# A change to a kernel

A Trainium2 kernel in Tile. Each change is traced through the code before it is run; then its result is given, and at the end why.

## The inputs

From the reference program:

~~~python
D_MODEL = 1024
BATCH = 1
SEQ = 256
DEPTH = 2
HEAD_DIM = 64
ATTN_SCALE = HEAD_DIM ** -0.5
ROPE_THETA = 10000.0
Q_BLOCK = 128
NEG_INF = -1e30
NORM_EPS = 1e-6
A_HEADS = D_MODEL // (4 * HEAD_DIM)
A_KV_HEADS = max(1, A_HEADS // 2)
A_WINDOW = 128
B_HEADS = D_MODEL // (4 * HEAD_DIM)
B_KV_HEADS = 1
CMP_STRIDE = 16
CMP_LEN = 2 * CMP_STRIDE
CMP_HIDDEN = 4 * HEAD_DIM
SLC_LEN = 64
SLC_TOPK = 16
NSA_WINDOW = 512
SLC_FORCED_SCORE = 1e9
C_HEAD_DIM = 128
C_HEADS = D_MODEL // (2 * C_HEAD_DIM)
CONV_WIDTH = 4
GDN_CHUNK = 64
D_FF_RAW = -(-8 * D_MODEL // 3)
D_FF = -(-D_FF_RAW // 256) * 256
A_Q = A_HEADS * HEAD_DIM
A_KV = A_KV_HEADS * HEAD_DIM
B_Q = B_HEADS * HEAD_DIM
B_KV = B_KV_HEADS * HEAD_DIM
B_GATES = 3 * B_HEADS
C_QK = C_HEADS * C_HEAD_DIM
MIX_WIDTH = A_Q + B_Q + C_QK
IN_SPLITS = (A_Q, A_KV, A_KV, B_Q, B_KV, B_KV, B_KV, B_KV, B_KV, B_KV, B_GATES, 3 * C_QK, C_QK, C_HEADS, C_HEADS)
IN_WIDTH = sum(IN_SPLITS)
DEPTH_2 = 1
N_MEM = 256
CHUNK = 128
def setup_inputs(seed=0):
    out = dict(first_inputs(seed))
    for name, value in second_inputs(seed + 1).items():
        if name != "x":
            out[name + "_2"] = value
    return out
def setup_inputs(seed=0):
    import zlib
    import numpy as np
    out = dict(_drawn_inputs(seed))
    spreads = {}
    factors = {'ada_b': 2.738,
     'attn_sinks': 8.0,
     'cmp_k_w1': 3.826,
     'cmp_k_w2': 3.483,
     'cmp_pe_k': 8.0,
     'cmp_pe_v': 4.766,
     'gdn_A_log': 3.168,
     'ffn1_norm_2': 5.863,
     'mix_norm_2': 2.848,
     'sgu_ln_g_2': 8.0,
     'sgu_ln_b_2': 8.0,
     'out_norm_a_2': 5.605,
     'out_norm_b_2': 5.472,
     'cross_norm_2': 8.0,
     'mem_norm_2': 8.0,
     'ffn2_norm_2': 8.0,
     'final_norm_2': 2.754}
    for name, (base, spread) in spreads.items():
        noise = np.random.default_rng([zlib.crc32(name.encode()), seed]).standard_normal(out[name].shape)
        drawn = base * np.exp(spread * noise) if base else spread * noise
        out[name] = jnp.asarray(drawn.astype(out[name].dtype))
    for name, factor in factors.items():
        out[name] = (out[name] * factor).astype(out[name].dtype)
    return out
~~~

## The kernel

This version passes the check below. Parts that the changes do not touch are left out, as marked.

~~~python
import math
from collections import OrderedDict
import numpy as np
import concourse.bass as bass
import concourse.tile as tile
from concourse import mybir
F32 = mybir.dt.float32
F32R = mybir.dt.float32r
I32 = mybir.dt.int32
AF = mybir.ActivationFunctionType
OP = mybir.AluOpType
AX = mybir.AxisListType
PSUM = bass.MemoryType.PSUM
D = 1024
S = 256
L = 2
FF = 2816
NF = FF // 128
EPS = 1e-6
LN_EPS = 1e-5
NEG = -1e30
CHUNK_COLS = 1104
A_HEAD_ORDER = (0, 2, 1, 3)
# ... lines 24 to 42 left out
WIN = _win_groups()
def _plan():
# ... lines 45 to 50 left out
        for g, cols in WIN.items():
# ... lines 52 to 79 left out
    out = OrderedDict()
    off = 0
    for k, spec in p.items():
        n = 1024 if spec is None or isinstance(spec, int) else sum(len(s[2]) * len(s[3]) for s in spec)
        out[k] = (off, n, spec)
        off += 128 * n
    return out, off
PLAN, WBIG = _plan()
def _pack_weights(inputs):
    big = np.empty(WBIG, np.float32)
    for k, (off, n, spec) in PLAN.items():
        dst = big[off:off + 128 * n].reshape(128, n)
        if isinstance(spec, int):
            dst[:] = inputs["ada_w"][k[1]][:, 128 * spec:128 * spec + 128].T
            continue
        if spec is None:
            _, l, j = k
            for half, name in enumerate(("cmp_k_w1", "cmp_v_w1")):
                w = inputs[name][l].reshape(32, 64, 256)[4 * j:4 * j + 4]
                dst[64 * half:64 * half + 64] = w.transpose(1, 0, 2).reshape(64, n)
            continue
        o = 0
        for name, l, kcs, cols in spec:
            w = inputs[name][l]
            c0, c1 = cols[0], cols[-1] + 1
            cs = slice(c0, c1) if cols == list(range(c0, c1)) else cols
            for kc in kcs:
                dst[:, o:o + len(cols)] = w[128 * kc:128 * kc + 128, cs]
                o += len(cols)
    return big
class _Cols:
    def __init__(self):
        self.at, self.n = {}, 0
    def add(self, name, n):
        self.at[name] = (self.n, n)
        self.n += n
COLS = _Cols()
for _l in range(L):
    for _n, _c in (("norm_mix", 8), ("norm_ffn", 8), ("ada_b", 48), ("conv", 48), ("gdn_norm", 1),
                   ("pe", 32), ("w2k", 256), ("w2v", 128)):
        COLS.add((_n, _l), _c)
for _n in ("ffn1_norm_2", "mix_norm_2", "out_norm", "cross_norm_2", "mem_norm_2", "ffn2_norm_2", "fin1", "fin2", "sgu_b"):
    COLS.add(_n, 8)
ROWS = _Cols()
for _l in range(L):
    for _n in ("sink", "A_log", "dt"):
        ROWS.add((_n, _l), 4)
ROWS_N = ROWS.n
CONST = _Cols()
for _n, _c in (("ident", 128), ("upper", 128), ("after", 128), ("one", 128), ("ropec", 128), ("ropes", 128),
               ("caus1", 256), ("band1", 256), ("cmpm", 32), ("cmpv", 32), ("sel", 32),
               ("lev", 128), ("levt", 7 * 128), ("dil1", 256), ("freq", 8)):
    CONST.add(_n, _c)
def _consts():
    out = np.zeros((128, CONST.n), np.float32)
    def put(name, a):
        o, n = CONST.at[name]
        out[:, o:o + n] = np.asarray(a, np.float32).reshape(128, n)
    p = np.arange(128)
    r, c = p[:, None], p[None, :]
    put("ident", r == c)
    put("upper", r <= c)
    put("after", r > c)
    put("one", np.ones((128, 128)))
    inv = (np.float32(1.0) / (np.float32(10000.0) ** (np.arange(0, 64, 2, dtype=np.float32) / np.float32(64)))).astype(np.float32)
    cc, ss = np.zeros((128, 2, 64)), np.zeros((128, 2, 64))
    for t in range(2):
        ang = ((t * 128 + p).astype(np.float32)[:, None] * inv[None, :]).astype(np.float32).astype(np.float64)
        cc[:, t] = np.concatenate([np.cos(ang), np.cos(ang)], 1)
        ss[:, t] = np.concatenate([-np.sin(ang), np.sin(ang)], 1)
    put("ropec", cc)
    put("ropes", ss)
    m = np.where(c <= r, 0.0, NEG)
    put("caus1", np.concatenate([np.zeros((128, 128)), m], 1))
# ... lines 154 to 165 left out
    for i in range(7):
        b = 1 << i
        off = (r // (2 * b) == c // (2 * b)) & (r // b % 2 == 0) & (c // b % 2 == 1)
        if i == 0:
            put("lev", -1.0 * off)
        levt[:, i] = -1.0 * off.T
    put("levt", levt)
    def dil(dist):
        n = ((dist >= 0) & (dist <= 128)).astype(int)
        n = n + ((dist >= 0) & (dist % 4 == 0)) + ((dist >= 0) & (dist % 16 == 0))
        return np.where(n > 0, np.log(np.maximum(n, 1)), NEG)
# ... lines 177 to 180 left out
def _pack(inputs):
    i = inputs
    cols = np.zeros((128, COLS.n), np.float32)
    def put(name, a):
        o, n = COLS.at[name]
        cols[:, o:o + n] = a.reshape(128, n)
# ... lines 187 to 222 left out
MARKS = None
def drain(a):
    for _ in a:
        pass
def merge(a, b):
    live = [a, b]
    while live:
        for g in list(live):
            if next(g, live) is live:
                live.remove(g)
class Net:
    def __init__(self, tc, ins, out):
        self.tc, self.nc, self.ins, self.out = tc, tc.nc, ins, out
        self.uid = 0
        self.pre = {}
    def xk(self, m):
        return self.x[:, m]
    def x2(self, b):
        return self.x[:, 2 * b:2 * b + 2].rearrange("p a t -> p (a t)")
    def name(self, n):
        self.uid += 1
        return f"{n}_{self.uid}"
    def halt(self, stop):
        self.n_done = getattr(self, "n_done", 0) + 1
        return self.n_done >= stop
    def mark(self, l):
        if MARKS is not None:
            MARKS.append((self.nc.next_id(), l))
    def bank(self, tag, bufs):
        return self.psum.tile([128, 512], F32, tag=self.name("pst"), name=self.name("ps" + tag))
    def ps(self):
        return self.bank("b", 4)
    def pi(self):
        return self.bank("i", 2)
    def pw(self):
        return self.bank("w", 2)
    def slot(self, n, width, dt, tag, bufs):
        nm = self.name(n)
        return self.work.tile([128, width], dt, tag=nm, name=nm)
    def g4(self, n="g4"):
        return self.slot(n, 1024, F32, "s4", self.n4)
    def g2(self, n="g2", dt=F32):
        return self.slot(n, 512, dt, "s2", self.n2)
    def c2(self, n="c2"):
        return self.slot(n, 512, F32, "c2", self.nc2)
    def g1(self, n="g1", dt=F32):
        nm = self.name(n)
        return self.common.tile([128, 256], dt, tag=nm, name=nm)
    def col(self, w, n="col", bufs=2):
        nm = self.name(n)
        return self.common.tile([128, w], F32, name=nm, tag=nm)
    def cc(self, name):
        o, n = CONST.at[name]
        return self.consts[:, o:o + n]
    def pc(self, name):
        o, n = COLS.at[name]
        return self.colt[:, o:o + n]
    def pr(self, name):
        o, n = ROWS.at[name]
        return self.rowt[:, o:o + n]
    def fetch(self, key, tag="raw", bufs=5):
        off, n, _ = PLAN[key]
        cols = CHUNK_COLS if tag == "raw" else 1024
        raw = self.raw.tile([128, cols], F32, tag=tag, name=self.name("raw"), bufs=bufs)
        w = self.ins["wbig"]
        self.nc.sync.dma_start(raw[:, :n], bass.AP(tensor=w.tensor, offset=w.offset + off, ap=[[n, 128], [1, n]]))
        return raw[:, :n]
    def ahead(self, keys):
        for k in keys:
            self.pre[k] = self.weight(k)
    def weight(self, key):
        if key in self.pre:
            return self.pre.pop(key)
        r = self.fetch(key)
        n = PLAN[key][1]
        hi = self.hl.tile([128, CHUNK_COLS], F32R, tag="hi", name=self.name("hi"))
        lo = self.hl.tile([128, CHUNK_COLS], F32R, tag="lo", name=self.name("lo"))
        self.nc.scalar.activation(hi[:, :n], r, AF.Copy)
        self.nc.vector.tensor_tensor(lo[:, :n], r, hi[:, :n].bitcast(F32), op=OP.subtract)
        return hi[:, :n], lo[:, :n]
    def mm(self, out, lhsT, rhs, start=True, stop=True):
        self.nc.tensor.matmul(out, lhsT, rhs, start=start, stop=stop)
    def mm3(self, out, l, r, start, stop):
        self.mm(out, l[0], r[0], start, False)
        self.mm(out, l[0], r[1], False, False)
        self.mm(out, l[1], r[0], False, stop)
    def tr(self, out, in_):
        self.nc.tensor.transpose(out, in_, self.cc("ident"))
    def b3(self, a, n):
        return a[:, None, :].to_broadcast([128, n, a.shape[1]])
    def bc(self, a, n):
        return a[:, :, None].to_broadcast([128, a.shape[1], n])
    def rstd(self, dst, src, n, scale, eps):
        self.nc.vector.tensor_scalar(dst, src, scale, eps, op0=OP.mult, op1=OP.add)
        self.nc.gpsimd.tensor_tensor(dst, dst, self.mhalf[:, :n], op=OP.pow)
    def row_rstd(self, halves, outs):
        n = len(halves)
        ss, r = self.col(2, "ss"), self.col(1, "rs")
        for i, (a, o) in enumerate(zip(halves, outs)):
            self.nc.scalar.activation(o, a, AF.Square, accum_out=ss[:, i:i + 1])
        if n == 2:
            self.nc.vector.tensor_tensor(ss[:, 0:1], ss[:, 0:1], ss[:, 1:2], op=OP.add)
        self.rstd(r, ss[:, 0:1], 1, 1.0 / (512 * n), EPS)
        return r
    def normed(self, halves, outs):
        r = self.row_rstd(halves, outs)
        for a, o in zip(halves, outs):
            self.nc.vector.tensor_scalar(o, a, r, None, op0=OP.mult)
    def split(self, src, hi, lo):
        self.nc.scalar.activation(hi, src, AF.Copy)
        self.nc.vector.tensor_tensor(lo, src, hi.bitcast(F32), op=OP.subtract)
    def to_hT(self, xn, scale, hi, lo, kcs):
        nc = self.nc
        banks = [self.ps() for _ in range(len(kcs) // 2)]
        for t in range(2):
            for i, kc in enumerate(kcs):
                o = (i % 2) * 256 + t * 128
                c = kc % 4 * 128
                self.tr(banks[i // 2][:, o:o + 128], xn[t][kc // 4][:, c:c + 128])
        for i, kc in enumerate(kcs):
            p, s = banks[i // 2][:, (i % 2) * 256:(i % 2) * 256 + 256], scale[:, kc:kc + 1]
            nc.scalar.activation(hi(kc), p, AF.Copy, scale=s)
            nc.vector.scalar_tensor_tensor(lo(kc), p, s, hi(kc).bitcast(F32), op0=OP.mult, op1=OP.subtract)
    def square(self, b, gain=None):
        sq = self.c2("sq2")
        if gain is None:
            self.nc.scalar.activation(sq, self.x2(b), AF.Square)
        else:
            for j in range(2):
                m = 2 * b + j
                self.nc.scalar.activation(sq[:, j * 256:j * 256 + 256], self.xk(m), AF.Square, scale=gain[:, m:m + 1])
        if b == 3:
            return [sq[:, :256], sq[:, 256:]]
        s = self.g1("sqs")
        self.nc.vector.tensor_tensor(s, sq[:, :256], sq[:, 256:], op=OP.add)
        return [s]
    def sums(self, sq):
        p = self.pi()
        for i, s in enumerate(sq):
            for t in range(2):
                self.mm(p[:, t:t + 1], s[:, t * 128:t * 128 + 128], self.cc("one")[:, 0:1], i == 0 and t == 0,
                        i == len(sq) - 1 and t == 1)
        return p[:, :2]
    def spread(self, r):
        p = self.pi()
        for t in range(2):
            self.mm(p[:, t * 128:t * 128 + 128], r[:, t:t + 1].to_broadcast([128, 128]), self.cc("ident"))
        return p[:, :256]
    def token_rstd(self, sq):
        r = self.col(2, "trs")
        self.rstd(r, self.sums(sq), 2, 1.0 / D, EPS)
        return r
    def norm_block(self, m, R, scale, shift, hi, lo):
        v, act = self.nc.vector, self.nc.scalar
        t = self.g1("hv")
        v.scalar_tensor_tensor(t, self.xk(m), scale[:, m:m + 1], R, op0=OP.mult, op1=OP.mult)
        if shift is None:
            self.split(t, hi(m), lo(m))
        else:
            b = shift[:, m:m + 1]
            act.activation(hi(m), t, AF.Identity, bias=b)
            v.scalar_tensor_tensor(lo(m), t, b, hi(m).bitcast(F32), op0=OP.add, op1=OP.subtract)
    def scaled(self, m, scale, hi, lo):
        s = scale[:, m:m + 1]
        self.nc.scalar.activation(hi(m), self.xk(m), AF.Copy, scale=s)
        self.nc.vector.scalar_tensor_tensor(lo(m), self.xk(m), s, hi(m).bitcast(F32), op0=OP.mult, op1=OP.subtract)
    def new_hT(self):
        t = [self.hpool.tile([128, 8, 256], F32R, tag=n, name=self.name(n)) for n in ("hhi", "hlo")]
        return [lambda kc, a=a: a[:, kc] for a in t]
    def pairs(self, n=4):
        t = [[self.common.tile([128, 512], F32R, tag="oT", name=self.name("oT"), bufs=8) for _ in range(2)] for _ in range(n)]
        return [lambda kc, w=w: t[kc // 2][w][:, (kc % 2) * 256:(kc % 2) * 256 + 256] for w in range(2)], t
    def norm_hT(self, sq, scale, shift=None, dst=None):
        self.mark("norm")
        hi, lo = dst or self.new_hT()
        R = self.spread(self.token_rstd(sq))
        for m in range(8):
            self.norm_block(m, R, scale, shift, hi, lo)
        return hi, lo
    def ws(self, keys, hT, turns=False):
        p = self.pw()
        n = len(keys)
        w = [[a.rearrange("p (k c) -> p k c", k=8) for a in self.weight(key)] for key in keys] if turns else None
        order = [(j, kc) for kc in range(8) for j in range(n)] if turns else [(j, kc) for j in range(n) for kc in range(8)]
        for j, kc in order:
            if not turns and kc == 0:
                w = {j: [a.rearrange("p (k c) -> p k c", k=8) for a in self.weight(keys[j])]}
            o = p[:, j * 256:j * 256 + 256]
            if turns:
                first, last = (j, kc) == order[0], (j, kc) == order[-1]
            else:
                first, last = kc == 0, kc == 7
            self.mm3(o, (w[j][0][:, kc], w[j][1][:, kc]), (hT[0](kc), hT[1](kc)), first, last)
        return p
    def tok(self, keys, hT, outs):
        n = 8 // len(keys)
        for i, key in enumerate(keys):
            wh, wl = (a.rearrange("p (k c) -> p k c", k=n) for a in self.weight(key))
            for t in range(2):
                ts = slice(t * 128, t * 128 + 128)
                for k in range(n):
                    kc = n * i + k
                    self.mm3(outs[t], (hT[0](kc)[:, ts], hT[1](kc)[:, ts]), (wh[:, k], wl[:, k]), kc == 0, kc == 7)
    def accs(self):
        return [self.ps() for _ in range(4)]
    def into(self, accs, m, l, w, first, last):
        o = accs[m // 2][:, (m % 2) * 256:(m % 2) * 256 + 256]
        ms = slice(m * 128, m * 128 + 128)
        self.mm3(o, (w[0][:, ms], w[1][:, ms]), l, first and m % 2 == 0, last and m % 2 == 1)
    def rows(self, accs, t, l, w, first, last):
        ts = slice(t * 128, t * 128 + 128)
        for h in range(2):
            hs = slice(h * 512, h * 512 + 512)
            self.mm3(accs[t][h], (l[0][:, ts], l[1][:, ts]), (w[0][:, hs], w[1][:, hs]), first, last)
    def project(self, name, l, oT, accs, after=(), late=2):
        key = lambda j: (name, l, j) if l is not None else (name, j)
        self.mark("proj")
        for j in range(8 - late):
# ... lines 441 to 443 left out
        ws = [self.weight(key(j)) for j in range(8 - late, 8)]
        self.ahead(after)
        for b in range(4):
            for i, w in enumerate(ws):
                j = 8 - late + i
                for m in (2 * b, 2 * b + 1):
                    self.into(accs, m, (oT[0](j), oT[1](j)), w, False, j == 7)
    def setup(self):
        nc, ins = self.nc, self.ins
        self.mark("pre")
        self.consts = self.fix.tile([128, CONST.n], F32, name="constt")
        self.colt = self.fix.tile([128, COLS.n], F32, name="colt")
        self.rowt = self.fix.tile([128, ROWS_N], F32, name="rowt")
        self.x = self.fix.tile([128, 8, S], F32, name="xres")
        self.mhalf = self.fix.tile([128, 8], F32, name="mhalf")
        self.crow = self.fix.tile([128, D], F32, name="crow")
        nc.scalar.dma_start(self.colt, ins["cols"])
        nc.scalar.dma_start(self.consts[:, :128], ins["consts"][:, :128])
        nc.vector.memset(self.mhalf, -0.5)
        r = ins["c"]
        nc.scalar.dma_start(self.crow, bass.AP(tensor=r.tensor, offset=r.offset, ap=[[0, 128], [1, D]]))
        nc.scalar.activation(self.crow, self.crow, AF.Silu)
        self.mod = {}
    def setup2(self):
        nc, ins = self.nc, self.ins
        nc.scalar.dma_start(self.consts[:, 128:], ins["consts"][:, 128:])
        r = ins["rows"]
        nc.scalar.dma_start(self.rowt, bass.AP(tensor=r.tensor, offset=r.offset, ap=[[0, 128], [1, ROWS_N]]))
    def ada(self, l, js):
        nc = self.nc
        self.mark("ada")
        if l not in self.mod:
            self.mod[l] = self.fix.tile([128, 48], F32, name=f"mod{l}")
        m = self.mod[l]
        for j in js:
            w = self.fetch(("ada", l, j), "side", 2)
            self.nc.vector.tensor_tensor_reduce(w, w, self.crow, 1.0, 0.0, OP.mult, OP.add, m[:, j:j + 1])
    def ada_bias(self, l, j0, j1):
        m = self.mod[l][:, j0:j1]
        self.nc.vector.tensor_tensor(m, m, self.pc(("ada_b", l))[:, j0:j1], op=OP.add)
    def mod_scale(self, l, norm, which):
        s = self.col(8, "msc")
        self.nc.vector.scalar_tensor_tensor(s, self.mod[l][:, 8 * which:8 * which + 8], 1.0, self.pc((norm, l)),
                                            op0=OP.add, op1=OP.mult)
        return s
    def residual(self, accs, gate=None, factor=None, scale=None, gain=None):
        v = self.nc.vector
        self.mark("resid")
        hT = self.new_hT() if scale is not None else None
        out, out2 = [], []
        for b in range(4):
            if gate is not None:
                for m in (2 * b, 2 * b + 1):
                    a = accs[b][:, (m % 2) * 256:(m % 2) * 256 + 256]
                    v.scalar_tensor_tensor(self.xk(m), a, gate[:, m:m + 1], self.xk(m), op0=OP.mult, op1=OP.add)
            elif factor is not None:
                v.scalar_tensor_tensor(self.x2(b), accs[b], factor, self.x2(b), op0=OP.mult, op1=OP.add)
            else:
                v.tensor_tensor(self.x2(b), accs[b], self.x2(b), op=OP.add)
            if scale is not None:
                for m in (2 * b, 2 * b + 1):
                    self.scaled(m, scale, *hT)
            else:
                out += self.square(b)
        if scale is not None:
            for b in range(4):
                out += self.square(b)
                if gain is not None:
                    out2 += self.square(b, gain)
        res = [out] + ([out2] if gain is not None else [])
        return (res, hT) if scale is not None else out
    def spread_sb(self, r):
        R = self.common.tile([128, 256], F32, tag="R", name=self.name("R"), bufs=1)
        self.nc.scalar.activation(R, self.spread(r), AF.Copy)
        return R
    def ffn(self, b, hT, side=None, R=None, after=()):
        nc = self.nc
        self.mark("ffn")
        accs = self.accs()
        p = self.ws([("gate", b, 0), ("up", b, 0)], hT, True)
        late = []
        for f in range(NF):
            a, hi, lo = self.g1("fa"), self.g1("fhi", F32R), self.g1("flo", F32R)
            if R is not None:
                s = self.c2("gu")
# ... lines 529 to 550 left out
        return accs
    def sigmoid_cols(self, dst, src):
        nc = self.nc
        nc.scalar.activation(dst, src, AF.Exp, scale=-1.0)
        nc.vector.tensor_scalar(dst, dst, 1.0, None, op0=OP.add)
        nc.vector.reciprocal(dst, dst)
    def softplus_cols(self, dst, y, n):
        v = self.nc.vector
        a, s, s2, q = (self.col(n, f"sp{i}") for i in range(4))
# ... lines 560 to 571 left out
        v.scalar_tensor_tensor(dst, y, 0.0, q, op0=OP.max, op1=OP.add)
    def mixer(self, l, hT, after=()):
# ... lines 574 to 576 left out
        vt = self.work.tile([128, 2, 276], F32, tag="vt", name=self.name("vt"))
# ... lines 578 to 609 left out
        G = []
# ... lines 611 to 622 left out
        hi, oT = self.pairs()
        self.attention(l, hT, vt, gates, kcf, vcmp, oT)
        accs = self.accs()
# ... lines 626 to 643 left out
    def head(self, l, hT, g, i, w, dT, eg, egr, beta):
# ... lines 645 to 649 left out
        qkv = self.work.tile([128, 3, 256], F32, tag="qkv", name=self.name("qkv"))
# ... lines 651 to 663 left out
        sq = self.c2("sq")
# ... lines 665 to 703 left out
    def inverse(self, w):
# ... lines 705 to 709 left out
        N, X, E = w["N"], self.c2("X"), self.c2("E")
        v.tensor_tensor(u4(X), u4(N), self.b3(self.cc("lev"), 4), op=OP.mult)
        v.tensor_tensor(u4(X), u4(X), self.b3(self.cc("ident"), 4), op=OP.add)
# ... lines 713 to 782 left out
    def compress(self, l, hT, out):
# ... lines 784 to 815 left out
        hT1, hv, kcf, vcmp = (self.work.tile([128] + s, F32, tag=n, name=self.name(n)) for n, s in
# ... lines 817 to 833 left out
    def masked(self, out, src, mask, mx):
        self.nc.vector.tensor_tensor_reduce(out, src, mask, 1.0, -3.0e38, OP.add, OP.max, mx)
    def attention(self, l, hT, vt, gates, kcf, vcmp, oT):
# ... lines 837 to 839 left out
        C = cc("ropec").rearrange("p (t d) -> p t d", t=2)
# ... lines 841 to 862 left out
        def fm(srcs, scale, n):
            p = self.ps()
            for j, s in enumerate(srcs):
                for t in range(2):
                    self.tr(p[:, j * 256 + t * 128:j * 256 + t * 128 + 128], s(t))
            o = self.g2(n)
            act.activation(o, p, AF.Copy, scale=scale)
            return o.rearrange("p (j t) -> p j t", j=2)
# ... lines 871 to 891 left out
        sc = self.work.tile([128, 2, 4, 16], F32, tag="sc", name=self.name("sc"))
        pc = self.work.tile([128, 2, 4, 32], F32, tag="pcm", name=self.name("pcm"))
# ... lines 894 to 916 left out
        PA = []
# ... lines 918 to 966 left out
        PB = {}
        for t in range(2):
            nk = 128 * (t + 1)
            mask = cc("caus1")[:, 128:] if t == 0 else cc("caus1")
            for heads in ((0, 2), (1, 3)) if t == 0 else ((0,), (1,), (2,), (3,)):
                n = 2 * len(heads)
                p = self.ps()
# ... lines 974 to 993 left out
        for h in range(4):
            if h % 2 == 0:
# ... lines 996 to 1000 left out
                k1 = self.g2("k1Tb")
                act.activation(k1, p, AF.Copy)
            p = self.ps()
            for br in range(2):
                for t in range(2):
                    o = br * 256 + t * 128
                    self.tr(p[:, o:o + 128], PB[t, h, br][:, 0:128])
            k0 = self.g2("k0Tb")
            act.activation(k0, p, AF.Copy)
            rows = slice(64 * (h % 2), 64 * (h % 2) + 64)
            oc = (h // 2) * 256
            self.mm(po[rows, oc:oc + 256], vcmp[:, h], pcT, True, False)
            for br in range(2):
                vs = slice(128 + 64 * br, 192 + 64 * br)
                self.mm(po[rows, oc:oc + 256], vt[:, 0, vs], k0[:, br * 256:br * 256 + 256], False, False)
                o = (2 * (h % 2) + br) * 128
                self.mm(po[rows, oc + 128:oc + 256], vt[:, 1, vs], k1[:, o:o + 128], False, br == 1)
        self.split(po, *oT[1])
    def row_bcast(self, name, n, off=0):
        r = self.ins[name]
        t = self.g2("row")
        self.nc.scalar.dma_start(t[:, :n], bass.AP(tensor=r.tensor, offset=r.offset + off, ap=[[0, 128], [1, n]]))
        return t
    def mem_load(self):
        for b in range(4):
            self.nc.sync.dma_start(self.x[:, 2 * b:2 * b + 2], self.ins["mem"][:, 2 * b:2 * b + 2])
    def mem_kv(self):
        nc = self.nc
        self.memk = self.dram.tile([128, 2048], F32, name="memk")
        self.memv = self.dram.tile([128, 2048], F32, name="memv")
        mT, _ = self.pairs()
        self.norm_hT([s for b in range(4) for s in self.square(b)], self.pc("mem_norm_2"), dst=mT)
        for b in range(4):
            self.nc.scalar.dma_start(self.x[:, 2 * b:2 * b + 2], self.ins["x"][:, 2 * b:2 * b + 2])
        self.mark("mem")
        for j in range(4):
            p = self.ws([("wk", 2 * j), ("wk", 2 * j + 1)], mT, j == 0)
            k = self.g2("memk")
            nc.scalar.activation(k, p, AF.Copy)
            nc.sync.dma_start(self.memk[:, 512 * j:512 * j + 512], k)
        accs = [[self.ps() for _ in range(2)] for _ in range(2)]
        for j in range(8):
            w = self.weight(("wv", j))
            for t in range(2):
                self.rows(accs, t, (mT[0](j), mT[1](j)), w, j == 0, j == 7)
        for t in range(2):
            for h in range(2):
                k = self.g2("memv")
                nc.scalar.activation(k, accs[t][h], AF.Copy)
                o = t * 1024 + h * 512
                nc.sync.dma_start(self.memv[:, o:o + 512], k)
    def angles(self):
        nc = self.nc
        v = nc.vector
        self.mark("angles")
        pi = self.work.tile([128, 2], I32, tag="posi", name="posi")
        nc.scalar.dma_start(pi, self.ins["pos"])
        pf, ang = self.col(2, "pf"), self.col(16, "ang")
        v.tensor_copy(pf, pi)
        v.tensor_tensor(ang.rearrange("p (t f) -> p t f", t=2), self.b3(self.cc("freq"), 2), self.bc(pf, 8), op=OP.mult)
        c1 = 6.28125
        c2 = float((np.array([2 * math.pi - c1], np.float32).view(np.uint32) & np.uint32(0xFFFFF000)).view(np.float32)[0])
        c3 = 2 * math.pi - c1 - c2
        out = []
        for shift in (0.25, 0.0):
            n, r = self.col(16, "rn"), self.col(16, "rr2")
            magic = 12582912.0
            v.tensor_scalar(n, ang, 1.0 / (2 * math.pi), shift, op0=OP.mult, op1=OP.add)
            v.tensor_scalar(n, n, magic, None, op0=OP.add)
            v.tensor_scalar(n, n, magic, None, op0=OP.subtract)
            for c in (c1, c2, c3):
                v.scalar_tensor_tensor(r, n, -c, ang if c == c1 else r, op0=OP.mult, op1=OP.add)
            if shift:
                v.tensor_scalar(r, r, math.pi / 2, None, op0=OP.add)
            v.tensor_scalar(r, r, 3.1415925, -3.1415925, op0=OP.min, op1=OP.max)
            nc.scalar.activation(r, r, AF.Sin)
            out.append(r.rearrange("p (t f) -> p t f", t=2))
        return out
    def mixer2(self, hT, r, cs, sn, after=()):
        nc, cc = self.nc, self.cc
        v, act = nc.vector, nc.scalar
        self.mark("2.gelu")
        lng, lnb = self.row_bcast("lng", 512), self.row_bcast("lnb", 512)
        wsg = self.g4("wsg")
        nc.scalar.dma_start(wsg.rearrange("p (g i) -> p g i", g=8), self.ins["sguw"])
        w8 = wsg.rearrange("p (g i) -> p g i", g=8)
        v.tensor_tensor(w8, w8, self.b3(cc("upper"), 8), op=OP.mult)
        def proj(n):
            ps = [self.pw() for _ in range(2)]
            self.tok([("win2", n, h) for h in range(4)], hT, ps)
            return ps
        vg, u = self.g4("vg"), self.g4("u")
        pv = proj(1)
        for t in range(2):
            x = vg[:, t * 512:t * 512 + 512]
            act.activation(x, pv[t], AF.Gelu, scale=r[:, t:t + 1])
            xg = x.rearrange("p (g c) -> p g c", g=8)
            mu, var = self.col(8, "mu"), self.col(8, "var")
            v.tensor_reduce(mu, xg, op=OP.add, axis=AX.X)
            v.tensor_scalar(mu, mu, 1.0 / 64, None, op0=OP.mult)
            v.tensor_tensor(xg, xg, self.bc(mu, 64), op=OP.subtract)
            sq = self.g2("vsq")
            act.activation(sq, x, AF.Square)
            v.tensor_reduce(var, sq.rearrange("p (g c) -> p g c", g=8), op=OP.add, axis=AX.X)
            self.rstd(var, var, 8, 1.0 / 64, LN_EPS)
# ... lines 1106 to 1111 left out
        yT, _ = self.pairs()
# ... lines 1113 to 1116 left out
        for g in range(8):
            o = pm[g // 4][:, (g % 4) * 128:(g % 4) * 128 + 128]
            self.mm(o.rearrange("p (n c) -> p n c", n=2), w8[:, g], vt[:, :, g])
        sb = self.pc("sgu_b")
        for t in range(2):
            mx = self.g2("mixed")
# ... lines 1123 to 1130 left out
        for which in range(2):
            ps = proj(2 + which)
            x = self.g4("qk2")
            for t in range(2):
                act.activation(x[:, t * 512:t * 512 + 512], ps[t], AF.Copy, scale=r[:, t:t + 1])
            for t in range(2):
                h8 = x[:, t * 512:t * 512 + 512].rearrange("p (h d) -> p h d", h=8)
                x1, x2 = h8[:, :, 0:8], h8[:, :, 8:16]
                tm = [self.work.tile([128, 8, 8], F32, tag="rot2", name=self.name("rot2")) for _ in range(4)]
                cb, sb2 = (self.b3(a[:, t], 8) for a in (cs, sn))
                v.tensor_tensor(tm[0], x1, cb, op=OP.mult)
                v.tensor_tensor(tm[1], x2, sb2, op=OP.mult)
# ... lines 1143 to 1158 left out
        for t in range(2):
            act.activation(va[:, t * 512:t * 512 + 512], ps[t], AF.Copy, scale=r[:, t:t + 1])
        self.mark("2.dil")
        P = {}
        sums = [self.col(8, "sums2") for _ in range(2)]
        for t in range(2):
            nk = 128 * (t + 1)
            mask = cc("dil1")[:, 128:] if t == 0 else cc("dil1")
            hb = 4 // (t + 1)
            for b in range(8 // hb):
# ... lines 1169 to 1181 left out
                for kb in range(t + 1):
# ... lines 1183 to 1185 left out
                    pt = self.g2("pt2")
                    act.activation(pt[:, :hb * 128], p[:, :hb * 128], AF.Copy)
                    for i in range(hb):
                        P[t, heads[i], kb] = pt[:, i * 128:i * 128 + 128]
            p = self.pi()
            for h in range(8):
                for kb in range(t + 1):
# ... lines 1193 to 1196 left out
            v.tensor_tensor(yb.rearrange("p (h e) -> p h e", h=8), p.rearrange("p (h e) -> p h e", h=8),
                            self.bc(sums[t], 64), op=OP.mult)
            self.normed([yb], [y[t][:, 512:]])
        y = [[a[:, :512], a[:, 512:]] for a in y]
        self.to_hT(y, self.pc("out_norm"), yT[0], yT[1], range(0, 4))
        self.to_hT(y, self.pc("out_norm"), yT[0], yT[1], range(4, 8))
        accs = self.accs()
        self.project("wout2", None, yT, accs, after)
        return accs
    def cross(self, hT, r, after=()):
        nc = self.nc
        v, act = nc.vector, nc.scalar
        self.mark("cross")
        memk, memv = [self.g2("mk") for _ in range(4)], [self.g4("mv") for _ in range(2)]
        for h in range(4):
            nc.scalar.dma_start(memk[h], self.memk[:, 512 * h:512 * h + 512])
        for t in range(2):
            nc.scalar.dma_start(memv[t], self.memv[:, 1024 * t:1024 * t + 1024])
        oh, oT = self.pairs()
        for h in range(4):
            p = self.ws([("wq", 2 * h), ("wq", 2 * h + 1)], hT, h == 0)
            q = self.g2("xq")
            act.activation(q, p, AF.Copy, scale=1.0 / 16)
            p = self.ps()
            for t in range(2):
                for c in range(2):
                    self.mm(p[:, t * 256:t * 256 + 256], q[:, c * 256 + t * 128:c * 256 + t * 128 + 128],
                            memk[h][:, c * 256:c * 256 + 256], c == 0, c == 1)
            s = self.g2("xs")
            mx, sm = self.col(2, "xm"), self.col(2, "xsm")
            pv = p.rearrange("p (t k) -> p t k", t=2)
            v.tensor_reduce(mx, pv, op=OP.max, axis=AX.X)
            v.scalar_tensor_tensor(mx, mx, -1.0, r, op0=OP.mult, op1=OP.mult)
# ... lines 1230 to 1240 left out
            pt = self.g2("xpt")
            act.activation(pt, p, AF.Copy)
            p = self.ps()
            for e in range(2):
                for kb in range(2):
                    self.mm(p[:, e * 256:e * 256 + 256], memv[kb][:, h * 256 + e * 128:h * 256 + e * 128 + 128],
                            pt[:, kb * 256:kb * 256 + 256], kb == 0, kb == 1)
            self.split(p, *oT[h])
        accs = self.accs()
        self.project("wo", None, oh, accs, after)
        return accs
    def run(self, ctx, stop=99):
        from contextlib import ExitStack
        tc, nc = self.tc, self.nc
        pool = lambda n, b, c=ctx, **k: c.enter_context(tc.tile_pool(name=n, bufs=b, **k))
# ... lines 1256 to 1259 left out
        self.hpool = pool("hT", 1)
        self.dram = pool("dram", 1, space=bass.MemoryType.DRAM)
        self.psum = pool("psum", None, space=PSUM)
        self.n1 = 8
        self.pools = [self.fix, self.common, self.raw, self.hl, self.hpool]
        self.setup()
        def finish(unused=None):
            for t in range(2):
                for k in range(2):
                    p = self.ps()
                    for j in range(4):
                        self.tr(p[:, j * 128:j * 128 + 128], self.xk(4 * k + j)[:, t * 128:t * 128 + 128])
                    o = self.c2("out")
                    nc.scalar.activation(o, p, AF.Copy)
                    nc.sync.dma_start(self.out[t * 128:t * 128 + 128, k * 512:k * 512 + 512], o)
        with ExitStack() as c1:
            self.work = pool("work1", None, c1)
            self.pools.append(self.work)
            self.nc2, self.n2 = 17, 13
            self.mem_load()
            self.setup2()
            self.ada(0, range(0, 16))
            self.ada_bias(0, 0, 16)
            self.mem_kv()
            sq = [s for b in range(4) for s in self.square(b)]
            first = lambda b: [("gate", b, 0), ("up", b, 0)]
            for l in range(L):
                hT = self.norm_hT(sq, self.mod_scale(l, "norm_mix", 1), self.mod[l][:, 0:8])
                sq = self.residual(self.mixer(l, hT, first(l)), gate=self.mod[l][:, 16:24])
                if self.halt(stop): return finish()
                hT = self.norm_hT(sq, self.mod_scale(l, "norm_ffn", 4), self.mod[l][:, 24:32])
                def side(f):
                    if l == 0:
                        js = [(0, 40 + f)] if f < 8 else [(1, j) for j in range(48) if j * 14 // 48 == f - 8]
                        for q, j in js:
                            self.ada(q, [j])
                accs = self.ffn(l, hT, side, after=[("win", 1, "tok", i) for i in range(2)] if l == 0 else first(2))
                if l == 0:
                    self.ada_bias(0, 40, 48)
                    self.ada_bias(1, 0, 48)
                    sq = self.residual(accs, gate=self.mod[l][:, 40:48])
                if self.halt(stop): return finish(self.residual(accs, gate=self.mod[l][:, 40:48]) if l else None)
            g12 = self.col(8, "g12", 1)
            nc.vector.tensor_tensor(g12, self.pc("fin1"), self.pc("ffn1_norm_2"), op=OP.mult)
            sq, hT = self.residual(accs, gate=self.mod[1][:, 40:48], scale=g12, gain=self.pc("fin1"))
        with ExitStack() as c2:
            self.work = pool("work2", None, c2)
            self.pools.append(self.work)
            self.n4, self.n2, self.nc2 = 8, 9, 4
            self.mark("norm")
            v = nc.vector
            r = self.token_rstd(sq[0])
            r2 = self.col(2, "r2")
            v.tensor_tensor(r2, r, r, op=OP.mult)
            v.tensor_tensor(r2, self.sums(sq[1]), r2, op=OP.mult)
            self.rstd(r2, r2, 2, 1.0 / D, EPS)
            v.tensor_tensor(r2, r2, r, op=OP.mult)
            R2 = self.spread_sb(r2)
            R = self.spread(r)
            for m in range(8):
                v.scalar_tensor_tensor(self.xk(m), self.xk(m), self.pc("fin1")[:, m:m + 1], R, op0=OP.mult, op1=OP.mult)
            cs, sn = self.angles()
            accs = self.ffn(2, hT, R=R2, after=[("win2", 1, h) for h in range(2)])
            (sq,), hT = self.residual(accs, factor=0.5, scale=self.pc("mix_norm_2"))
            if self.halt(stop): return finish()
            accs = self.mixer2(hT, self.token_rstd(sq), cs, sn, [("wq", 0), ("wq", 1)])
            (sq,), hT = self.residual(accs, scale=self.pc("cross_norm_2"))
            if self.halt(stop): return finish()
            accs = self.cross(hT, self.token_rstd(sq), first(3))
            (sq,), hT = self.residual(accs, scale=self.pc("ffn2_norm_2"))
            if self.halt(stop): return finish()
            R = self.spread_sb(self.token_rstd(sq))
            diag = self.g4("diag").rearrange("p (m c) -> p m c", m=8)
            for m in range(8):
                v.tensor_scalar(diag[:, m], self.cc("ident"), self.pc("fin2")[:, m:m + 1], None, op0=OP.mult)
            sq = self.residual(self.ffn(3, hT, R=R), factor=0.5)
            if self.halt(stop): return finish()
            self.mark("fin")
            banks = {(t, k): (self.pw() if k else self.ps()) for t in range(2) for k in range(2)}
            for k in range(2):
                for j in range(4):
# ... lines 1341 to 1343 left out
            for t in range(2):
                for k in range(2):
# ... lines 1346 to 1350 left out
                    nc.sync.dma_start(self.out[t * 128:t * 128 + 128, k * 512:k * 512 + 512], o)
def build(tc, ins, out, stop=99):
    from contextlib import ExitStack
    with ExitStack() as ctx:
        net = Net(tc, ins, out)
        net.run(ctx, stop)
_OUT = (1, S, D)
def kernel(**inputs):
# ... lines 1359 to 1362 left out
    arrays, ins = {}, {}
    for name, a in packed.items():
        arrays[f"in_{name}_dram"] = a
        ins[name] = nc.dram_tensor(f"in_{name}_dram", a.shape, mybir.dt.from_np(a.dtype), kind="ExternalInput").ap()
    out = nc.dram_tensor("out_0_dram", (S, D), F32, kind="ExternalOutput").ap()
# ... lines 1368 to 1372 left out
~~~

## The check

Each version is built for the chip and then run in the instruction-level simulator with its race detector on. The run must end, and the outputs must be finite and agree with the reference within bounds. A version can fail by a data race, a semaphore race, a deadlock, NaN or inf, wrong values, a read of memory that it has not written, or a refusal by the build. The simulator fills memory that was never written with NaN and refuses most reads of bytes that still belong to an earlier tile. Tile gives a tile its slot at its first write; tiles of one tag take their slots in the order in which the code first writes them, while other ready work may be reordered; a deadlock over slots is found when the kernel is built.

## Change 1, to the kernel above

~~~diff
--- before.py
+++ after.py
@@ -343,10 +343,10 @@
             p, s = banks[i // 2][:, (i % 2) * 256:(i % 2) * 256 + 256], scale[:, kc:kc + 1]
             nc.scalar.activation(hi(kc), p, AF.Copy, scale=s)
             nc.vector.scalar_tensor_tensor(lo(kc), p, s, hi(kc).bitcast(F32), op0=OP.mult, op1=OP.subtract)
-    def square(self, b, gain=None):
+    def square(self, b, gain=None, x=None):
         sq = self.c2("sq2")
         if gain is None:
-            self.nc.scalar.activation(sq, self.x2(b), AF.Square)
+            self.nc.scalar.activation(sq, self.x2(b) if x is None else x, AF.Square)
         else:
             for j in range(2):
                 m = 2 * b + j
@@ -382,10 +382,11 @@
             b = shift[:, m:m + 1]
             act.activation(hi(m), t, AF.Identity, bias=b)
             v.scalar_tensor_tensor(lo(m), t, b, hi(m).bitcast(F32), op0=OP.add, op1=OP.subtract)
-    def scaled(self, m, scale, hi, lo):
+    def scaled(self, m, scale, hi, lo, x=None):
         s = scale[:, m:m + 1]
-        self.nc.scalar.activation(hi(m), self.xk(m), AF.Copy, scale=s)
-        self.nc.vector.scalar_tensor_tensor(lo(m), self.xk(m), s, hi(m).bitcast(F32), op0=OP.mult, op1=OP.subtract)
+        x = self.xk(m) if x is None else x
+        self.nc.scalar.activation(hi(m), x, AF.Copy, scale=s)
+        self.nc.vector.scalar_tensor_tensor(lo(m), x, s, hi(m).bitcast(F32), op0=OP.mult, op1=OP.subtract)
     def new_hT(self):
         t = [self.hpool.tile([128, 8, 256], F32R, tag=n, name=self.name(n)) for n in ("hhi", "hlo")]
         return [lambda kc, a=a: a[:, kc] for a in t]
@@ -457,18 +458,18 @@
         self.x = self.fix.tile([128, 8, S], F32, name="xres")
         self.mhalf = self.fix.tile([128, 8], F32, name="mhalf")
         self.crow = self.fix.tile([128, D], F32, name="crow")
-        nc.scalar.dma_start(self.colt, ins["cols"])
-        nc.scalar.dma_start(self.consts[:, :128], ins["consts"][:, :128])
+        nc.sync.dma_start(self.colt, ins["cols"])
+        nc.sync.dma_start(self.consts[:, :128], ins["consts"][:, :128])
         nc.vector.memset(self.mhalf, -0.5)
         r = ins["c"]
-        nc.scalar.dma_start(self.crow, bass.AP(tensor=r.tensor, offset=r.offset, ap=[[0, 128], [1, D]]))
+        nc.sync.dma_start(self.crow, bass.AP(tensor=r.tensor, offset=r.offset, ap=[[0, 128], [1, D]]))
         nc.scalar.activation(self.crow, self.crow, AF.Silu)
         self.mod = {}
     def setup2(self):
         nc, ins = self.nc, self.ins
-        nc.scalar.dma_start(self.consts[:, 128:], ins["consts"][:, 128:])
+        nc.sync.dma_start(self.consts[:, 128:], ins["consts"][:, 128:])
         r = ins["rows"]
-        nc.scalar.dma_start(self.rowt, bass.AP(tensor=r.tensor, offset=r.offset, ap=[[0, 128], [1, ROWS_N]]))
+        nc.sync.dma_start(self.rowt, bass.AP(tensor=r.tensor, offset=r.offset, ap=[[0, 128], [1, ROWS_N]]))
     def ada(self, l, js):
         nc = self.nc
         self.mark("ada")
@@ -1019,24 +1020,29 @@
     def row_bcast(self, name, n, off=0):
         r = self.ins[name]
         t = self.g2("row")
-        self.nc.scalar.dma_start(t[:, :n], bass.AP(tensor=r.tensor, offset=r.offset + off, ap=[[0, 128], [1, n]]))
+        self.nc.sync.dma_start(t[:, :n], bass.AP(tensor=r.tensor, offset=r.offset + off, ap=[[0, 128], [1, n]]))
         return t
     def mem_load(self):
+        self.mem = [self.c2("mem") for _ in range(4)]
         for b in range(4):
-            self.nc.sync.dma_start(self.x[:, 2 * b:2 * b + 2], self.ins["mem"][:, 2 * b:2 * b + 2])
+            self.nc.sync.dma_start(self.mem[b].rearrange("p (a t) -> p a t", a=2), self.ins["mem"][:, 2 * b:2 * b + 2])
     def mem_kv(self):
         nc = self.nc
         self.memk = self.dram.tile([128, 2048], F32, name="memk")
         self.memv = self.dram.tile([128, 2048], F32, name="memv")
         mT, _ = self.pairs()
-        self.norm_hT([s for b in range(4) for s in self.square(b)], self.pc("mem_norm_2"), dst=mT)
+        for m in range(8):
+            self.scaled(m, self.pc("mem_norm_2"), *mT, x=self.mem[m // 2][:, (m % 2) * 256:(m % 2) * 256 + 256])
+        r = self.token_rstd([s for b in range(4) for s in self.square(b, x=self.mem[b])])
+        R = self.spread_sb(r)
         for b in range(4):
-            self.nc.scalar.dma_start(self.x[:, 2 * b:2 * b + 2], self.ins["x"][:, 2 * b:2 * b + 2])
+            nc.sync.dma_start(self.x[:, 2 * b:2 * b + 2], self.ins["x"][:, 2 * b:2 * b + 2])
         self.mark("mem")
         for j in range(4):
             p = self.ws([("wk", 2 * j), ("wk", 2 * j + 1)], mT, j == 0)
             k = self.g2("memk")
-            nc.scalar.activation(k, p, AF.Copy)
+            nc.vector.tensor_tensor(k.rearrange("p (a t) -> p a t", a=2), p.rearrange("p (a t) -> p a t", a=2),
+                                    self.b3(R, 2), op=OP.mult)
             nc.sync.dma_start(self.memk[:, 512 * j:512 * j + 512], k)
         accs = [[self.ps() for _ in range(2)] for _ in range(2)]
         for j in range(8):
@@ -1046,7 +1052,7 @@
         for t in range(2):
             for h in range(2):
                 k = self.g2("memv")
-                nc.scalar.activation(k, accs[t][h], AF.Copy)
+                nc.scalar.activation(k, accs[t][h], AF.Copy, scale=r[:, t:t + 1])
                 o = t * 1024 + h * 512
                 nc.sync.dma_start(self.memv[:, o:o + 512], k)
     def angles(self):
@@ -1054,7 +1060,7 @@
         v = nc.vector
         self.mark("angles")
         pi = self.work.tile([128, 2], I32, tag="posi", name="posi")
-        nc.scalar.dma_start(pi, self.ins["pos"])
+        nc.sync.dma_start(pi, self.ins["pos"])
         pf, ang = self.col(2, "pf"), self.col(16, "ang")
         v.tensor_copy(pf, pi)
         v.tensor_tensor(ang.rearrange("p (t f) -> p t f", t=2), self.b3(self.cc("freq"), 2), self.bc(pf, 8), op=OP.mult)
@@ -1082,7 +1088,7 @@
         self.mark("2.gelu")
         lng, lnb = self.row_bcast("lng", 512), self.row_bcast("lnb", 512)
         wsg = self.g4("wsg")
-        nc.scalar.dma_start(wsg.rearrange("p (g i) -> p g i", g=8), self.ins["sguw"])
+        nc.sync.dma_start(wsg.rearrange("p (g i) -> p g i", g=8), self.ins["sguw"])
         w8 = wsg.rearrange("p (g i) -> p g i", g=8)
         v.tensor_tensor(w8, w8, self.b3(cc("upper"), 8), op=OP.mult)
         def proj(n):
@@ -1209,9 +1215,9 @@
         self.mark("cross")
         memk, memv = [self.g2("mk") for _ in range(4)], [self.g4("mv") for _ in range(2)]
         for h in range(4):
-            nc.scalar.dma_start(memk[h], self.memk[:, 512 * h:512 * h + 512])
-        for t in range(2):
-            nc.scalar.dma_start(memv[t], self.memv[:, 1024 * t:1024 * t + 1024])
+            nc.sync.dma_start(memk[h], self.memk[:, 512 * h:512 * h + 512])
+        for t in range(2):
+            nc.sync.dma_start(memv[t], self.memv[:, 1024 * t:1024 * t + 1024])
         oh, oT = self.pairs()
         for h in range(4):
             p = self.ws([("wq", 2 * h), ("wq", 2 * h + 1)], hT, h == 0)
@@ -1277,10 +1283,10 @@
             self.pools.append(self.work)
             self.nc2, self.n2 = 17, 13
             self.mem_load()
+            self.mem_kv()
             self.setup2()
             self.ada(0, range(0, 16))
             self.ada_bias(0, 0, 16)
-            self.mem_kv()
             sq = [s for b in range(4) for s in self.square(b)]
             first = lambda b: [("gate", b, 0), ("up", b, 0)]
             for l in range(L):
~~~

### Trace

1. The hunks in order.
 - `square(..., x=None)`: the source of the ScalarE Square may be a given AP; the output is still a `c2` tile from `work`.
 - `scaled(..., x=None)`: the same for the hi/lo split; outputs are `hi(m)` and `lo(m)`.
 - `setup` and `setup2`: five loads (`colt`, `consts[:, :128]`, `crow`, `consts[:, 128:]`, `rowt`) go from the scalar queue to the sync queue; same bytes.
 - `row_bcast`: scalar to sync queue.
 - `mem_load`: four new `c2("mem")` tiles `[128, 512]` receive `mem`, in place of `self.x`.
 - `mem_kv`: `norm_hT` is replaced by eight `scaled` calls, `token_rstd` and `spread_sb` (tag `R`, bufs=1); `x` is loaded on sync; the K drain becomes a VectorE multiply by `R`.
 - The V drain gains `scale=r[:, t:t + 1]`.
 - `angles`, `mixer2`, `cross`: loads go to sync.
 - `run`: `self.mem_kv()` moves ahead of `self.setup2()`, `self.ada(...)` and `self.ada_bias(...)`.

2. `square` and `scaled`. For m = 0 the source is `self.mem[0][:, 0:256]`, for m = 3 `self.mem[1][:, 256:512]`, for m = 7 `self.mem[3][:, 256:512]`. The DMA fills `mem[b]` viewed as `(a t)`, a = 2, from `ins["mem"][:, 2b:2b+2]`, so column block m % 2 of tile m // 2 is k-chunk m. All 512 columns of each tile are written before either reader in code order. The scale column is `self.pc("mem_norm_2")[:, m:m + 1]` in `colt`, which `setup` loads whole. `square(b, x=self.mem[b])` covers the same 512 columns. For b = 3 it returns two halves, so the list passed to `sums` has 1 + 1 + 1 + 2 = 5 entries. These closures rest on `nc.sync.dma_start(self.colt, ins["cols"])`.

3. Is the algebra still the norm? Before, K and V were products of `x * scale * rstd`. Now mT holds `x * scale`, and rstd, which depends only on the token, is factored out of the contraction over features. K comes from `ws`, whose bank holds `p[:, j * 256:j * 256 + 256]` with tokens along the free axis, j = 0, 1. `self.b3(R, 2)` is `[128, 2, 256]` with the token on the last axis, which matches `p.rearrange("p (a t) -> p a t", a=2)`. V comes from `rows`, whose output partitions are the tokens of block t, so `r[:, t:t + 1]` is the matching per-partition factor. Shapes and meaning agree.

4. Operand legality. The K drain reads one PSUM tensor (`p`) and one SBUF tensor (`R`) and writes SBUF fp32; the Trainium skill's PSUM page allows a VectorE instruction at most one PSUM tensor input, and this has one. The V drain is an ACTIVATE with a `[128,1]` scale operand, which the ScalarE page lists as allowed. `R` comes from `spread_sb`: an ACT copy out of PSUM, written before use. Nothing here is illegal.

5. The move in `run`. The new order is `setup`, `mem_load`, `mem_kv`, `setup2`, `ada`. What in `mem_kv` depends on something `setup2` or `ada` writes? Besides the four `mem` tiles and `ins["x"]`, the names it reads are `colt` (from `setup`), `self.mhalf` (memset in `setup`), weights from `wbig`, and constants through `cc`. `spread` uses `self.cc("ident")`; `CONST` adds "ident" first, so it occupies columns 0 to 127, loaded by `nc.sync.dma_start(self.consts[:, :128], ...)`. That one is covered.

6. `token_rstd` calls `self.sums(sq)`, and `sums` runs `self.mm(p[:, t:t + 1], s[:, t * 128:t * 128 + 128], self.cc("one")[:, 0:1], ...)`. Where is "one"? The list begins ("ident", 128), ("upper", 128), ("after", 128), ("one", 128). Offsets are 0, 128, 256 and 384, so the operand is `self.consts[:, 384:385]`. Which instruction writes that column? `setup` writes columns 0 to 127 only. The rest is written by `nc.sync.dma_start(self.consts[:, 128:], ins["consts"][:, 128:])` in `setup2`, now traced after `mem_kv`. The only other loader visible is the first slice; the omitted lines of `_consts` build the host array and do not write SBUF.

7. Could Tile still put the load first? Dependencies come from access order in the traced code: the matmul reads `consts[:, 384:385]` first and the DMA writes it later, a write-after-read, so the DMA is held until the matmul has read. No reordering can turn that into the right data. It is also not a race, since the pair is ordered, just in the wrong direction.

8. The first trip by hand. In `sums`, i = 0, t = 0: lhsT is `s[:, 0:128]`, squares of `mem`, written; rhs is column 384 of `consts`, 128 partitions, bytes never written. The tile has its slot, because columns 0 to 127 were written, so the bytes belong to `constt` itself; they are simply unset, which the simulator fills with NaN. All ten matmuls (5 entries, t = 0 and 1) use that column. If allowed to run on, `p[:, :2]` becomes NaN, then `r`, `R`, every K element and every V element. In the version before, `setup2` stood ahead of `mem_kv`, so the column was loaded. This fault is certain on every schedule.

9. Remaining places, briefly. `self.x`: the load of `ins["x"]` is now its first write, and the following `square(b)` reads it after; order holds. The four `mem` tiles add 4 × 2 KiB per partition to `work1` under unique tags; the pool sizes are in omitted lines of `run`, so no total can be formed. `R` (bufs=1) is last read by the K drain at j = 3, well before the next `spread_sb` in the second half.

10. The queue moves. The loads in `cross` read `self.memk` and `self.memv`, stored on the sync queue long before. Does sharing a queue order them? The Trainium skill's DMA page says the same queue does not order a read behind a write and a completion wait is needed; Tile tracks the DRAM tiles and emits that wait. In `mem_kv`, the store of `memk` on sync waits for VectorE, which waits on PE with weights fetched earlier on the same queue; nothing earlier on the queue depends on something later, so no cycle appears in the printed lines. `row_bcast` and `wsg` move likewise.

11. Weighing. The K and V factoring, the operands and the queue moves hold. The move of `mem_kv` ahead of `setup2` makes `sums` read the "one" column of `consts` before anything writes it, on every schedule. The fault met first is a read of never-written SBUF; NaN is what it would spread afterwards. The forecast is a failure as a read of unwritten memory, with NaN as the alternative label for the same fault.

Verdict before the run: it reads memory that it has not written, or goes out of bounds (chance of passing: 3 in 100).

### Result

The version read memory that it had not written, or went out of bounds.

~~~text
RuntimeError: Attempt to read data for sbuf tensor constt_75 (id: 6) accessed memory that's uninitialized
~~~

## Trying a fix

Steps 6 and 8 found this: `constt` in the message is the tile of `self.consts`, and the unset bytes are column 384, "one". The repair must trace `setup2` before `mem_kv`; swapping the two calls does so and leaves `mem_kv` ahead of `ada`.

~~~diff
--- before.py
+++ after.py
@@ -1284,6 +1284,6 @@
             self.nc2, self.n2 = 17, 13
             self.mem_load()
+            self.setup2()
             self.mem_kv()
-            self.setup2()
             self.ada(0, range(0, 16))
             self.ada_bias(0, 0, 16)
~~~

The DMA into `consts[:, 128:]` is now traced ahead of the matmuls in `sums`, so Tile makes them wait for it. The swap adds no tile. What remains is what the stop hid: four `mem` tiles of 2 KiB per partition, `R` used in the first half, and the factored K and V products. The space total rests on left-out lines, but allocation had already passed in the failing run, so the risk is small. Chance of passing: 92 in 100.

The patched version was refused by the build.

~~~text
PeakLoopError: pack FATAL on SB (fail_noalt): failing tile pcm_work1_87 (1024B), peak=184192, live_at_fail=184192, shortfall=1024B — no free window for the failing tile and no placed tile left to move out of its way: the committed schedule keeps more bytes live together than the packer could lay out
  line 1374, in kernel: with tile.TileContext(nc, auto_bufs=True) as tc:
~~~

### A second try, on top of the first

The run does not get as far as the simulator, so the first cause still stands, but its patch led to a layout of SBUF that does not fit. `pcm_work1_87` is the `pc` tile of `attention`, 2 * 4 * 32 * 4 = 1024 B, and the shortfall is the same 1024 B. Live bytes are 184192. The order with `mem_kv` first had been packed. Column 384 needs no swap: widening the slice in `setup` to 512 columns supplies "one" and restores that order. The change also took tag `R`, bufs=1, 256 * 4 = 1024 B, into the first half; the next use is in the second, so its slot likely spans `attention`. A `g1` tile of its own ends with the K drain.

~~~diff
--- before.py
+++ after.py
@@ -460,5 +460,5 @@
         self.crow = self.fix.tile([128, D], F32, name="crow")
         nc.sync.dma_start(self.colt, ins["cols"])
-        nc.sync.dma_start(self.consts[:, :128], ins["consts"][:, :128])
+        nc.sync.dma_start(self.consts[:, :512], ins["consts"][:, :512])
         nc.vector.memset(self.mhalf, -0.5)
         r = ins["c"]
@@ -468,5 +468,5 @@
     def setup2(self):
         nc, ins = self.nc, self.ins
-        nc.sync.dma_start(self.consts[:, 128:], ins["consts"][:, 128:])
+        nc.sync.dma_start(self.consts[:, 512:], ins["consts"][:, 512:])
         r = ins["rows"]
         nc.sync.dma_start(self.rowt, bass.AP(tensor=r.tensor, offset=r.offset, ap=[[0, 128], [1, ROWS_N]]))
@@ -1035,5 +1035,6 @@
             self.scaled(m, self.pc("mem_norm_2"), *mT, x=self.mem[m // 2][:, (m % 2) * 256:(m % 2) * 256 + 256])
         r = self.token_rstd([s for b in range(4) for s in self.square(b, x=self.mem[b])])
-        R = self.spread_sb(r)
+        R = self.g1("memR")
+        nc.scalar.activation(R, self.spread(r), AF.Copy)
         for b in range(4):
             nc.sync.dma_start(self.x[:, 2 * b:2 * b + 2], self.ins["x"][:, 2 * b:2 * b + 2])
@@ -1284,6 +1285,6 @@
             self.nc2, self.n2 = 17, 13
             self.mem_load()
+            self.mem_kv()
             self.setup2()
-            self.mem_kv()
             self.ada(0, range(0, 16))
             self.ada_bias(0, 0, 16)
~~~

Columns 0 to 511 are written before `sums` reads 384 and `spread` reads "ident"; `setup2` writes the rest, which `mem_kv` does not read. The order of calls is the one already packed, and the separate tile should take 1024 B off `attention`. The risk is the layout: a longer first load or the new tag may shift the schedule, and the pool lines are left out. The values of the factored norm are still unrun. Chance of passing: 79 in 100.

The patched version passed the check.

The pass confirms that widening the first load to 512 columns closes the read and that the layout fits; the patched version was not run on a chip. It is a cure and gives up no part of the change's order, only the shared tag `R` in `mem_kv`. That tag `R` caused the shortage was a guess, resting partly on left-out pool lines: no run tested the `memR` hunk apart from the restored call order. The first try said that the repair must trace `setup2` before `mem_kv`. That was too strict: it is enough that the column that `sums` reads as "one" is written by an instruction traced before it. The printed lines show no other place to mend.

## Why change 1 failed

A column must be written by an instruction traced before its first reader, since Tile orders a write and a read of the same bytes as the code writes them; the check's rule on unwritten memory makes the late load a failure. In the passing kernel `self.setup2()` stood ahead of `self.mem_kv()`, and that protected the same `sums` line.

The first try met a second limit. The tiles live together under the committed schedule must be laid out in SBUF, so an order of calls that is right for the data can still be refused by the build. The runs do not show which tile made the difference.

A chip would also be harmed by the first fault (not run): it would sum squares against whatever bytes lay in SBUF, making the factor on `memk` and `memv` wrong.

The trace in hindsight. The forecast was right, and by the real cause. Steps 6 and 7 decided it and hold: the offsets put "one" outside the slice that `setup` loads, and no schedule could place the later load first. The counts hold on recount: five entries from `square`, ten matmuls in `sums`, five loads moved in `setup` and `setup2`. Step 9 left the space total open because pool sizes are in omitted lines of `run`. That doubt was real: the failing version had been packed, the first try's swap of two calls was not, although it added no tile. The patched version keeps the algebra, the queue moves, the four `mem` tiles and `mem_kv` ahead of `setup2`, and its pass settles those doubts for the check only.

To carry over. When a call is moved ahead of a setup step that loads part of a constant table, compute the column offset of each constant that the call and its helpers read, and compare it with the slice already loaded. Where SBUF is nearly full, treat any new order of calls as a new layout that the build may refuse.
